# A change to a kernel

A Trainium2 kernel in raw Bass. Each change is traced through the code before it is run; then its result is given, and at the end why.

## The inputs

From the reference program:

~~~python
D_MODEL = 1024
BATCH = 1
SEQ = 256
DEPTH = 2
GRID_W = 64
CTX_LEN = 256
N_MIXERS = 4
HEAD_DIM = 64
ATTN_SCALE = HEAD_DIM ** -0.5
ROPE_THETA = 10000.0
NORM_EPS = 1e-6
Q_BLOCK = 128
N_MOD = 6
DA_HEADS = D_MODEL // (2 * HEAD_DIM)
NA_HEADS = D_MODEL // HEAD_DIM
NA_ROWS_MAX = 8
NA_COLS = 16
LRU_WIDTH = D_MODEL
LRU_BLOCK = 256
LRU_BLOCKS = LRU_WIDTH // LRU_BLOCK
LRU_CONV = 4
LRU_C = 8.0
GQA_Q_HEADS = D_MODEL // HEAD_DIM
GQA_KV_HEADS = GQA_Q_HEADS // 4
D_FF = 4 * D_MODEL
N_FOX = 6
N_DSA = 5
N_SB = 5
N_IDX_HEADS = 8
IDX_DIM = 64
TOPK_MAX = 256
N_MEM = 256
N_CA_HEADS = 4
CA_HEAD_DIM = 128
D_FF_2 = 2816
N_BRANCH = 3
HALF_STEP = 0.5
FGATE_BIAS_OFFSET = 3.0
FOX_W = N_FOX * HEAD_DIM
DSA_W = N_DSA * HEAD_DIM
SB_W = N_SB * HEAD_DIM
CA_W = N_CA_HEADS * CA_HEAD_DIM
IN_SPLITS = (3 * FOX_W, N_FOX, 3 * DSA_W, N_IDX_HEADS * IDX_DIM, IDX_DIM, N_IDX_HEADS, 3 * SB_W, N_BRANCH * D_MODEL)
_drawn_inputs = setup_inputs
def setup_inputs(seed=0):
    out = dict(first_inputs(seed))
    for name, value in second_inputs(seed + 1).items():
        if name != "x":
            out[name + "_2"] = value
    return out
def setup_inputs(seed=0):
    import zlib
    import numpy as np
    out = dict(_drawn_inputs(seed))
    spreads = {}
    factors = {'norm1_g': 6.374,
     'norm2_g': 3.005,
     'a_q_norm_g': 8.0,
     'a_k_norm_g': 8.0,
     'a_lambda_q1': 4.54,
     'a_lambda_k1': 5.833,
     'a_lambda_q2': 4.504,
     'a_lambda_k2': 5.464,
     'a_subln_g': 5.749,
     'b_q_norm_g': 8.0,
     'b_k_norm_g': 8.0,
     'b_rpb': 8.0,
     'ffn1_norm_2': 4.157,
     'mix_norm_2': 2.883,
     'b_fgate_2': 49.704,
     'ca_norm_2': 8.0,
     'mem_norm_2': 8.0,
     'ffn2_norm_2': 5.457,
     'final_norm_2': 7.895}
    for name, (base, spread) in spreads.items():
        noise = np.random.default_rng([zlib.crc32(name.encode()), seed]).standard_normal(out[name].shape)
        drawn = base * np.exp(spread * noise) if base else spread * noise
        out[name] = jnp.asarray(drawn.astype(out[name].dtype))
    for name, factor in factors.items():
        out[name] = (out[name] * factor).astype(out[name].dtype)
    return out
~~~

## The kernel

This version passes the check below. Parts that the changes do not touch are left out, as marked.

~~~python
import math
from contextlib import ExitStack
import numpy as np
import concourse.bass as bass
from concourse import mybir
F32 = mybir.dt.float32
F32R = mybir.dt.float32r
I32 = mybir.dt.int32
ALU = mybir.AluOpType
ACT = mybir.ActivationFunctionType
P = 128
D = 1024
KT = D // P
S = 256
CTX = slice(0, S)
LAT = slice(S, 2 * S)
ALL = slice(0, 2 * S)
DEPTH = 2
HEAD = 64
GRID_W = 64
FF1 = 4 * D
FF2 = 2816
N_MOD = 6
# ... lines 24 to 32 left out
RPB_R, RPB_C = 2 * NA_ROWS_MAX - 1, 2 * NA_COLS - 1
N_FOX, N_DSA, N_SB, N_IDX = 6, 5, 5, 8
# ... lines 35 to 50 left out
RING = 3
SPLIT = 2
# ... lines 53 to 68 left out
def constant_pack():
# ... lines 70 to 111 left out
    half = HEAD // 2
# ... lines 113 to 121 left out
        assert key not in self.where, key
# ... lines 123 to 127 left out
    def nth(self, key):
        return self.where[key] + 1
# ... lines 130 to 137 left out
    def more(self, sem, n=1):
        self.count[sem.name] = self.count.get(sem.name, 0) + n
        return self.count[sem.name]
# ... lines 141 to 147 left out
def head_norm(i, lag):
    h, rest = divmod(i - lag, 4)
    return h if rest == 0 and 0 <= h < DA_HEADS else None
def stick_step(i, lag):
    h, rest = divmod(i - lag, 2)
# ... lines 153 to 172 left out
def program(nc, I, out):
    ctx = ExitStack()
    with ctx:
        start = (nc.sbuf_base + 31) // 32 * 32
        here, where = [start], {}
        ctx.enter_context(nc.sbuf_tensor("arena", [P, ARENA // 4], F32))
# ... lines 179 to 187 left out
        def sem(name):
            sems[name] = ctx.enter_context(nc.semaphore(name))
            return sems[name]
        XT = place("XT", [P, KT, 2 * S])
        HTh = place("HTh", [P, KT, 2 * S], F32R)
        HTl = place("HTl", [P, KT, 2 * S], F32R)
# ... lines 194 to 205 left out
        MOD = place("MOD", [P, DEPTH, N_MOD * KT, 2])
        AM = place("AM", [P, 2, KT, 2])
        gq = place("gq", [P, 6])
        lamt = place("lamt", [P, 8])
        bfg = place("bfg", [P, DEPTH, N_FOX])
        RS = place("RS", [P, 2 * S])
        RM = place("RM", [P, S])
        XQ = place("XQ", [P, 2, 2 * S])
        T12 = place("T12", [P, 2, S])
        T1, T2 = T12[:, 0, :], T12[:, 1, :]
        NT = T12[:, :, :].rearrange("p a b -> p (a b)")
        Lb = place("Lb", [P, 4, 512])
        Pb = place("Pb", [P, 6, 512])
        PT = place("PT", [P, 2, 512])
        TMP = place("TMP", [P, 2, 512])
# ... lines 221 to 224 left out
        rs = place("rs", [P, 3, 2])
        rr = place("rr", [P, 3, 2])
# ... lines 227 to 261 left out
        M = G[:, 0:KT, :]
# ... lines 263 to 269 left out
        def bias_rows(c):
            out = []
            for t in range(2):
                for r in range(2):
                    at = 4 * c * RPB_R * RPB_C + (NA_ROWS_MAX - 1 - 2 * t - r) * RPB_C + NA_COLS - 1
                    for h in range(4):
                        src = bass.AP(tensor=I["b_rpb"].tensor, offset=at + h * RPB_R * RPB_C - (GRID_W - 1),
                                      ap=[[1, GRID_W], [RPB_C, S // GRID_W], [1, GRID_W]])
                        dst = bias[c][(1 - r) * GRID_W:(2 - r) * GRID_W, t, h, :].rearrange("p (a b) -> p a b", b=GRID_W)
                        out.append((dst, src))
            return out
# ... lines 281 to 283 left out
        O_AT = {"fox": 0, "dsa": 3, "sb": 6, "near": 0, "mem": 0}
# ... lines 285 to 287 left out
        a_full, a_free = sem("a_full"), sem("a_free")
        v_full, v_free = sem("v_full"), sem("v_free")
        A, V = Pool(pa, a_full, a_free), Pool(pv, v_full, v_free)
# ... lines 291 to 296 left out
        lo_ready = sem("lo_ready")
# ... lines 298 to 305 left out
        bias_late = [sem(f"bias_late{i}") for i in range(2)]
        bias_ok = sem("bias_ok")
        c_zero = sem("c_zero")
        c_ready = sem("c_ready")
        sq_ready = sem("sq_ready")
        h_ready = sem("h_ready")
# ... lines 312 to 317 stand in the diff
        lam_p = sem("lam_p")
        lam_e = sem("lam_e")
        pos_in = sem("pos_in")
        fb_ready = sem("fb_ready")
        ang_ok = sem("ang_ok")
# ... lines 323 to 328 stand in the diff
        z_dif = sem("z_dif")
        silu_ready = sem("silu_ready")
        log_ready = sem("log_ready")
# ... lines 332 to 340 left out
        blocks = []
# ... lines 342 to 350 left out
        def columns_of_modulation(m):
            layer, n = later_modulation(m)
            return I["w_mod"][layer], n * 256
        def first_weights(i):
            w = I["a_w_qkv" if i == 0 else "b_w_qkv"][0]
            if i == 0:
# ... lines 357 to 359 left out
                for n in range(12):
                    if n < 11:
                        columns(w, (n + 1) * 256, 256)
                    for src, c in later[2 * n:2 * n + 2] if n < 8 else later[8 + n:9 + n]:
                        columns(src, c, 256, False)
                for src, c in later[QK_MOD:]:
                    columns(src, c, 256, False)
# ... lines 367 to 372 stand in the diff
                    by_columns(I["w_mlp1"][i], c * n, (c + 1) * n)
                if c:
                    by_columns(I["w_mlp2"][i][(c - 1) * n:c * n], 0, D, SLOT // CHUNK)
        def ffn_weights(gu, down):
# ... lines 377 to 379 left out
            half = FF2 // 2
            for n in range(KT):
                for r in range(2):
                    columns(down[r * half:(r + 1) * half], n * P, P)
# ... lines 384 to 390 left out
        def second_weights(l):
# ... lines 392 to 409 left out
            head_out(I["w_sb_out_2"][l], N_SB, slice(HEAD, P))
            by_columns(I["w_out_2"][l], 0, D)
            by_columns(I["ca_w_kv_2"][l], 0, 2 * CA_W)
# ... lines 413 to 418 stand in the diff
            second_weights(l)
        splits = [i for i, b in enumerate(blocks) if b[0]]
        raws = [i for i, b in enumerate(blocks) if not b[0]]
        def loaded(i):
            return 16 * sum(len(blocks[j][3]) for j in range(i % RING, i + 1, RING))
        def halves_of(i):
            _, tiles, width, parts = blocks[i]
# ... lines 426 to 464 left out
        for name, key in (("norm1", "norm1_g"), ("norm2", "norm2_g"), ("bmod", "b_mod"), ("ffn1", "ffn1_norm_2"),
                          ("mix", "mix_norm_2"), ("ca", "ca_norm_2"), ("mem", "mem_norm_2"), ("ffn2", "ffn2_norm_2"),
                          ("subln", "a_subln_g")):
            put_rows(name, I[key].rearrange("l (k p) -> (l k) p", p=P))
        put_rows("final", I["final_norm_2"].rearrange("(k p) -> k p", p=P))
        for name, key in (("aq", "a_q_norm_g"), ("ak", "a_k_norm_g"), ("bq", "b_q_norm_g"), ("bk", "b_k_norm_g")):
# ... lines 471 to 479 left out
        def _(pe):
# ... lines 481 to 528 left out
            def ht(cols_):
                return lambda k: (HTh[:, k, cols_], HTl[:, k, cols_])
# ... lines 531 to 534 left out
            def linear(pool, key, n0, offsets, x, N, ready=False, rows=lambda k: slice(0, P), tile_ready=lo_ready):
                wh, wl = split_slot()
                tiles = wh.shape[1]
                def weight(k, c):
                    return wh[rows(k), k, c:c + P], wl[rows(k), k, c:c + P]
# ... lines 540 to 546 left out
            def side_by_side(keys, N, tiles, weight, x, tile_ready=lo_ready):
                banks = []
                for pool, key in keys:
                    if pool.taken():
                        pe.wait_ge(pool.free, pool.taken())
                    banks.append(pool.take(key))
                for k in range(tiles):
                    pe.wait_ge(tile_ready, seen.more(tile_ready))
                    for j, (pool, key) in enumerate(keys):
                        m = passes(banks[j][:, 0:N], weight(k, j), x(k), k == 0, k == tiles - 1)
                        if k == tiles - 1:
                            m.then_inc(pool.full, 1)
# ... lines 559 to 570 left out
            def norm(key, tcols):
                N = tcols.stop - tcols.start
                group(A, key, lambda b: b[:, 0:N],
                      [(C("ones")[:, 0:P], squares(k)[:, 0:N], lambda: pe.wait_ge(sq_ready, seen.more(sq_ready)))
                       for k in range(KT)])
# ... lines 576 to 619 left out
            def next_modulation(n):
                if n < LATER_MOD:
                    condition_rows(A, ("modr", n))
                if n:
                    pe.wait_ge(a_free, A.nth(("modr", n - 1)))
                    if A.taken():
                        pe.wait_ge(a_free, A.taken())
# ... lines 627 to 630 left out
            def attention(tag, kind, todo, scores, values, dv, o_rows, also=lambda i: None):
                for i in range(len(todo) + 3):
# ... lines 633 to 642 left out
                    if 0 <= i - 2 < len(todo):
                        u = i - 2
                        n = todo[u][2] // P
                        pe.wait_ge(pn_ready, seen.more(pn_ready))
                        if A.taken():
                            pe.wait_ge(a_free, A.taken())
                        b = A.take((tag, "T", u))
                        src = Pb[:, u % 3 * 2, :]
                        for t in range(n):
                            turn(b[:, t * P:(t + 1) * P], src[:, t * P:(t + 1) * P], a_full if t == n - 1 else None)
                    if i >= 3:
                        u = i - 3
                        h, qt, nk = todo[u]
                        pe.wait_ge(a_free, A.nth((tag, "T", u)))
# ... lines 657 to 664 left out
            def near_attention(tag):
                for s in range(len(NEAR_STEPS) + 3):
                    if s < len(NEAR_STEPS):
                        pair, t = NEAR_STEPS[s]
                        for m in range(2):
                            if V.taken():
                                pe.wait_ge(v_free, V.taken())
                            mm(V.take((tag, "S", s, m))[:, 0:512], Qn[sub(m), pair, t * P:(t + 1) * P],
# ... lines 673 to 679 stand in the diff
                            for k in range(4):
                                turn(b[:, k * P:(k + 1) * P], Pb[:, (s - 2) % 3 * 2 + m, k * P:(k + 1) * P],
                                     a_full if k == 3 else None)
                    if s >= 3:
                        pair, t = NEAR_STEPS[s - 3]
                        pe.wait_ge(a_free, A.nth((tag, "T", s - 3, 1)))
# ... lines 686 to 694 left out
            def first_layer(i):
                if i == 0:
                    modulation(0)
                else:
                    norm(("n1", i), ALL)
                tiles = qk_tiles(i)
                order = len(tiles)
                for j in range(order + 2):
                    if j < order:
                        if j % 2 == 0:
                            wh, wl = split_slot()
                            at = state["block"]
                        c = tiles[j][1]
# ... lines 708 to 717 stand in the diff
                            used(A, ("qk", i, j), at)
                    if 0 <= j - 1 < order:
                        c = tiles[j - 1][1]
                        n = c.stop - c.start
                        pe.wait_ge(a_free, A.nth(("qk", i, j - 1)))
# ... lines 723 to 725 left out
                    if j >= 2 and i == 0:
                        pe.wait_ge(qn_ready, seen.more(qn_ready))
                        group(V, ("qr", i, j - 2), lambda b: b[:, 0:S], [(C("pairs"), tiles[j - 2][0][:, LAT], None)])
# ... lines 729 to 734 left out
                if i == 0:
                    pe.wait_ge(q_ready, seen.more(q_ready, order))
                    todo = units("diff")
                    pe.wait_ge(a_free, A.nth((("v", i, 3), 3)))
# ... lines 739 to 753 left out
                    src = ht(ALL)
                else:
                    pe.wait_ge(qn_ready, seen.more(qn_ready, order))
                    pe.wait_ge(a_free, A.nth((("v", i, 3), 3)))
# ... lines 758 to 760 left out
                    src = quarters(lambda k: O_AT["near"] + k)
# ... lines 762 to 764 left out
                for c in range(FF1 // P // CHUNK + 1):
# ... lines 766 to 773 left out
                    if c:
                        pe.wait_ge(lo_ready, seen.more(lo_ready, CHUNK))
# ... lines 776 to 779 left out
            def ffn(l, which):
                tag = ("f", l, which)
                for j in range(FF2 // P):
                    wh, wl = split_slot()
                    keys = [(V, (tag, "g", j)), (V, (tag, "u", j))]
                    def weight(k, s):
                        return wh[:, k, s * P:(s + 1) * P], wl[:, k, s * P:(s + 1) * P]
# ... lines 787 to 794 left out
                half = FF2 // P // 2
# ... lines 796 to 964 left out
            for t in range(2):
                for half in range(2):
                    if A.taken():
                        pe.wait_ge(a_free, A.taken())
# ... lines 969 to 973 left out
        def _(act):
            seen = Seen()
            steps = [0]
            def step(ins):
                steps[0] += 1
                ins.then_inc(act_step, 1)
                act.wait_ge(act_step, steps[0])
            qn_base = [0]
            prepared = [0]
            def prepare(parts=(0, 1)):
                p = prepared[0]
                if p == len(splits):
                    return
                prepared[0] += parts[-1]
                i = splits[p]
                if parts[0] == 0:
                    act.wait_ge(w_ready[i % RING], loaded(i))
                    if p >= SPLIT:
                        full, value = done[splits[p - SPLIT]]
                        act.wait_ge(full, value)
                for half in parts:
                    for rows, a, b in halves_of(i)[half]:
                        ins = nc.scalar.activation(Wh[rows, p % SPLIT, a:b], ring[rows, i % RING, a:b], ACT.Copy)
                    ins.then_inc(w_hi, 1)
            def rounded(hi, t):
                act.wait_ge(t_ready, seen.more(t_ready))
                nc.scalar.activation(hi, t, ACT.Copy).then_inc(hi_ready, 1)
            def square(k, tcols, source):
                act.wait_ge(v_free, V.nth(source))
                nc.scalar.activation(squares(k)[:, 0:tcols.stop - tcols.start], XT[:, k, tcols], ACT.Square).then_inc(sq_ready, 1)
# ... lines 1004 to 1017 left out
            def inverse_root(root, mean, sums, count):
# ... lines 1019 to 1021 left out
                nc.scalar.activation(root, root, ACT.Exp, scale=-0.5).then_inc(a_free, 1)
            def shifted(shift, tcols, layer):
                for k in range(KT):
                    act.wait_ge(t_ready, seen.more(t_ready))
                    for half, w in halves(tcols):
                        ins = nc.scalar.activation(HTh[:, k, half], TMP[:, k % 2, half], ACT.Identity,
                                                   bias=MOD[:, layer, shift * KT + k, w:w + 1])
                    ins.then_inc(hi_ready, 1)
            def norm(key, tcols, root, shift=None, mean=XQ[:, 0, :], split=False, layer=0, rest=False):
                N = tcols.stop - tcols.start
                act.wait_ge(a_full, A.nth(key))
                b = A.bank(key)
                inverse_root(root[:, 0:N], mean[:, 0:N], b[:, 0:N], D)
# ... lines 1035 to 1042 stand in the diff
            def halves(tcols):
                return [x for x in ((CTX, 1), (LAT, 0)) if tcols in (x[0], ALL)]
            def copy(key, dst, src, scale=1.0, func=ACT.Copy):
                act.wait_ge(a_full, A.nth(key))
                b = A.bank(key)
                nc.scalar.activation(dst, src(b), func, scale=scale).then_inc(a_free, 1)
            def next_modulation(n):
                if n < LATER_MOD:
                    copy(("modr", n), modtwo[:, n % 2, :], lambda b: b[:, 0:256])
                if n:
                    act.wait_ge(a_full, A.nth(("modt", n - 1)))
                    b = A.bank(("modt", n - 1))
                    layer, block = later_modulation(n - 1)
                    for j in range(2):
                        t = 2 * block + j
                        ins = nc.scalar.activation(MOD[:, layer, t, :], b[:, 2 * j:2 * j + 2], ACT.Identity,
                                                   bias=col("bmod", layer * N_MOD * KT + t))
                    ins.then_inc(a_free, 1)
            def attention(tag, kind, todo, also=lambda i: None, after=lambda i: None):
                maps = 2 if kind == "diff" else 1
                for i in range(len(todo) + 2):
                    if i < len(todo):
                        n = todo[i][2]
                        for m in range(maps):
                            act.wait_ge(v_free, V.nth((tag, "S", i, m)))
                            nc.scalar.activation(Pb[:, i % 3 * 2 + m, 0:n], Lb[:, i % 2 * 2 + m, 0:n], ACT.Exp,
                                                 bias=nm[:, i % 2, m:m + 1], scale=-1.0,
                                                 accum_out=rs[:, i % 3, m:m + 1]).then_inc(p_ready, 1)
# ... lines 1071 to 1076 left out
            def near_attention(tag):
                for s in range(len(NEAR_STEPS) + 2):
                    if s < len(NEAR_STEPS):
                        for m in range(2):
                            act.wait_ge(v_free, V.nth((tag, "S", s, m)))
                            nc.scalar.activation(Pb[:, s % 3 * 2 + m, :], Lb[:, s % 2 * 2 + m, :], ACT.Exp,
                                                 bias=nm[:, s % 2, m:m + 1], scale=-1.0,
                                                 accum_out=rs[:, s % 3, m:m + 1]).then_inc(p_ready, 1)
# ... lines 1085 to 1087 left out
            def first_layer(i):
                if i == 0:
                    log_exp_table()
                    for k in range(KT):
                        square(k, ALL, ("x", k))
                    norm(("n1", i), ALL, RS)
                    for _ in range(SPLIT):
# ... lines 1095 to 1101 stand in the diff
                        dst, c, _ = tiles[t]
                        n = c.stop - c.start
                        act.wait_ge(a_full, A.nth(("qk", i, t)))
                        b = A.bank(("qk", i, t))
                        made = backward(b[:, 0:n]) if i and t < KT else b[:, 0:n]
                        nc.scalar.activation(dst[:, 0:n], made, ACT.Copy)
                        nc.scalar.activation(SQ[:, t % 2, 0:n], made, ACT.Square).then_inc(a_free, 1)
                        if t % 2:
                            prepare()
                    if j >= 1:
                        c = tiles[j - 1][1]
                        n = c.stop - c.start
                        act.wait_ge(a_full, A.nth(("qs", i, j - 1)))
                        b = A.bank(("qs", i, j - 1))
# ... lines 1116 to 1121 stand in the diff
                for n in range(4):
                    for t in range(4):
                        copy((("v", i, n), t), Va[:, t, n * 256:(n + 1) * 256], lambda b: b[:, 0:256])
# ... lines 1125 to 1128 left out
                if i == 0:
                    todo = units("diff")
                    def head_norms(step_):
# ... lines 1132 to 1136 left out
                        if h is not None:
                            act.wait_ge(a_full, A.nth(("os", i, h)))
                            b = A.bank(("os", i, h))
                            inverse_root(RQ[:, h % 2, :], XQ[:, h % 2, :], b[:, 0:512], P)
# ... lines 1141 to 1147 left out
                        if h is not None:
                            rounded(HTh[:, h, :], TMP[:, h % 2, :])
                    attention(("att", i), "diff", todo, head_norms)
                    for step_ in range(len(todo) + 2, HEAD_NORM_STEPS):
# ... lines 1152 to 1160 stand in the diff
                    square_block(("o", i), n, 2, tc)
                norm(("n2", i), tc, RS, 3, layer=i, rest=True)
                for c in range(FF1 // P // CHUNK + 1):
                    if i == DEPTH - 1 and c == MEMORY_CHUNK + 1:
                        for k in range(KT):
                            square(k, CTX, ("m", k))
                        norm(("nm",), CTX, RM, None, SQ[:, 0, :])
                    if c < FF1 // P // CHUNK:
                        if c >= 2:
                            act.wait_ge(v_full, V.nth((("dn", i, c - 2), KT - 1)))
                        for j in range(CHUNK):
                            copy((("up", i), c * CHUNK + j), XQ[:, j % 2, 0:N], lambda b: b[:, 0:N], 1.0, ACT.Relu)
# ... lines 1173 to 1253 left out
                pairs_of((tag, "qk"), [x[:, t, :] for x, t in pair_tiles(q, k)], lambda j: SCALE if j < 3 else 1.0)
# ... lines 1255 to 1334 left out
            src = [I[x][0].rearrange("(t p) d -> p t d", p=P) for x in ("ctx", "x")]
# ... lines 1336 to 1359 left out
        def _(dve):
            seen = Seen()
            steps = [0]
            v = nc.vector
            def step(ins):
                steps[0] += 1
                ins.then_inc(dve_step, 1)
                dve.wait_ge(dve_step, steps[0])
            def halves(tcols):
                return [x for x in ((CTX, 1), (LAT, 0)) if tcols in (x[0], ALL)]
            def copy_in(key, dst, src, lo=None):
                dve.wait_ge(v_full, V.nth(key))
                b = V.bank(key)
                ins = v.tensor_copy(dst, src(b))
                if lo is not None:
                    step(ins)
                    ins = v.tensor_tensor(lo, src(b), dst.bitcast(F32), ALU.subtract)
                ins.then_inc(v_free, 1)
            prepared = [0]
            def prepare(parts=(0, 1)):
                p = prepared[0]
                if p == len(splits):
                    return
                prepared[0] += parts[-1]
                i = splits[p]
                for half in parts:
                    dve.wait_ge(w_hi, 2 * p + half + 1)
                    for rows, a, b in halves_of(i)[half]:
                        ins = v.tensor_tensor(Wl[rows, p % SPLIT, a:b], ring[rows, i % RING, a:b],
                                              Wh[rows, p % SPLIT, a:b].bitcast(F32), ALU.subtract)
                    ins.then_inc(w_split, 1)
            def rest(hi, lo, t):
# ... lines 1392 to 1434 left out
            def newton(r, x, t):
                step(v.scalar_tensor_tensor(t, r, -0.5, r, ALU.mult, ALU.mult))
                step(v.tensor_tensor(t, t, x, ALU.mult))
                step(v.scalar_tensor_tensor(r, t, 1.5, r, ALU.add, ALU.mult))
# ... lines 1439 to 1441 left out
            def normed(terms, shift):
                for k in range(KT + 1):
                    if k < KT:
                        for half, gain, r in terms:
                            ins = v.scalar_tensor_tensor(TMP[:, k % 2, half], XT[:, k, half], gain(k), r, ALU.mult, ALU.mult)
                        ins.then_inc(t_ready, 1)
                    if k:
                        j = k - 1
                        dve.wait_ge(hi_ready, seen.more(hi_ready))
                        for half, _, _ in terms:
                            t, hi = TMP[:, j % 2, half], HTh[:, j, half].bitcast(F32)
                            ins = v.scalar_tensor_tensor(HTl[:, j, half], t, shift(j, half), hi, ALU.add, ALU.subtract)
                        ins.then_inc(lo_ready, 1)
                        dve.wait_ge(lo_ready, seen.more(lo_ready))
# ... lines 1456 to 1467 left out
            def norm(key, name, k0):
                root(key, RS, S)
                normed_quarters(LAT, lambda k: col(name, k0 + k), RS[:, 0:S], X_AT)
# ... lines 1471 to 1481 left out
            def residual(keys, factor, tiles=range(KT), per_block=0):
                for k in tiles:
                    dve.wait_ge(v_full, V.nth(keys(k)))
                    b = V.bank(keys(k))
                    v.scalar_tensor_tensor(XT[:, k, LAT], b[:, 0:S], factor, XT[:, k, LAT],
                                           ALU.mult, ALU.add).then_inc(v_free, 1)
# ... lines 1488 to 1492 left out
            def attention(tag, kind, todo, mask, scale, o_dst, also=lambda i: None):
                maps = 2 if kind == "diff" else 1
                for i in range(len(todo) + 3):
                    if i < len(todo):
                        n = todo[i][2]
                        for m in range(maps):
# ... lines 1499 to 1501 left out
                            v.tensor_tensor_reduce(Lb[:, i % 2 * 2 + m, 0:n], b[:, 0:n], mask(*todo[i]), -scale, -NEG,
                                                   ALU.add, ALU.min, nm[:, i % 2, m:m + 1]).then_inc(v_free, 1)
                    if 0 <= i - 1 < len(todo):
# ... lines 1505 to 1509 left out
                        if maps == 1:
                            v.tensor_scalar(p0, p0, rr[:, u % 3, 0:1], None, ALU.mult).then_inc(pn_ready, 1)
                        else:
                            step(v.tensor_tensor(rr[:, u % 3, 1:2], rr[:, u % 3, 1:2], lamt[:, 5:6], ALU.mult))
                            step(v.tensor_scalar(p0, p0, rr[:, u % 3, 0:1], None, ALU.mult))
                            v.scalar_tensor_tensor(p0, Pb[:, u % 3 * 2 + 1, 0:n], rr[:, u % 3, 1:2], p0,
                                                   ALU.mult, ALU.add).then_inc(pn_ready, 1)
# ... lines 1517 to 1523 left out
            def near_attention(tag):
                for s in range(len(NEAR_STEPS) + 3):
                    if s < len(NEAR_STEPS):
# ... lines 1527 to 1529 left out
                        for m in range(2):
# ... lines 1531 to 1535 left out
                            step(v.tensor_tensor_reduce(Lb[:, at, CTX], b[:, CTX], zeros(S), -1.0, -NEG,
                                                        ALU.add, ALU.min, first))
                            v.tensor_tensor_reduce(Lb[:, at, LAT], b[:, LAT], bias[h // 4][:, t, h % 4, :], -1.0, first,
# ... lines 1539 to 1545 stand in the diff
                        copy_in((tag, "O", s - 3), quarter(HTh, j)[:, t * P:(t + 1) * P],
                                lambda b: backward(b[:, 0:P]), quarter(HTl, j)[:, t * P:(t + 1) * P])
            def two_heads(at):
                def place_of(h, t):
                    r, q = sub(h), slice(t * P, (t + 1) * P)
                    return r, quarter(HTh, at + h // 2)[r, q], quarter(HTl, at + h // 2)[r, q]
                return place_of
            def rotated(x, m, key, cos, sin):
                step(v.tensor_tensor(T1[0:m, :], x, cos[0:m, :], ALU.mult))
                dve.wait_ge(v_full, V.nth(key))
                b = V.bank(key)
                v.tensor_tensor(T2[0:m, :], b[0:m, 0:S], sin[0:m, :], ALU.mult).then_inc(v_free, 1)
                dve.wait_ge(v_free, V.nth(key))
                v.tensor_tensor(x, T1[0:m, :], T2[0:m, :], ALU.add).then_inc(q_ready, 1)
                dve.wait_ge(q_ready, seen.more(q_ready))
            def first_layer(i):
                if i == 0:
                    modulation()
# ... lines 1564 to 1579 stand in the diff
                        x, c, which = tiles[j]
                        n = c.stop - c.start
                        if j % 2:
                            prepare()
                        r = RQ[:, j % 2, 0:n]
                        dve.wait_ge(a_free, A.nth(("qs", i, j)))
                        newton(r, XQ[:, j % 2, 0:n], NT[:, 0:n])
                        g = gq[:, 2 * i + (which == "k"):2 * i + (which == "k") + 1]
                        v.scalar_tensor_tensor(x[:, 0:n], x[:, 0:n], g, r, ALU.mult, ALU.mult).then_inc(qn_ready, 1)
                        dve.wait_ge(qn_ready, seen.more(qn_ready))
                    if i == 0 and j >= 1:
                        rotated(tiles[j - 1][0][:, LAT], P, ("qr", i, j - 1), C("cos"), C("sin"))
                for _ in range(4 if i else 2):
                    prepare()
                if i == 0:
                    todo = units("diff")
                    def head_norms(step_):
                        h = head_norm(step_, 10)
                        if h is not None:
                            r = RQ[:, h % 2, :]
                            dve.wait_ge(a_free, A.nth(("os", i, h)))
# ... lines 1601 to 1613 left out
                    dve.wait_ge(a_free, A.nth(("modt", LATER_MOD - 1)))
# ... lines 1615 to 1622 left out
                for c in range(FF1 // P // CHUNK + 1):
# ... lines 1624 to 1627 left out
                    if c < FF1 // P // CHUNK:
                        for j in range(CHUNK):
                            key = (("up", i), c * CHUNK + j)
                            t = TMP[:, j % 2, 0:N]
                            dve.wait_ge(a_free, A.nth(key))
                            v.tensor_tensor(t, XQ[:, j % 2, 0:N], XQ[:, j % 2, 0:N], ALU.mult).then_inc(t_ready, 1)
# ... lines 1634 to 1643 left out
            def scaled(name, l, k):
                v.tensor_scalar(TMP[:, k % 2, 0:S], XT[:, k, LAT], col(name, l * KT + k), None, ALU.mult).then_inc(t_ready, 1)
# ... lines 1646 to 1701 left out
            def merge(l, br, blocks_=range(2)):
                dve.wait_ge(g_ready, 3 * l + br + 1)
                for n in [4 * c + j for c in blocks_ for j in range(4)]:
# ... lines 1705 to 1707 left out
                    dst = M[:, n, :] if br == 0 else T12[:, n % 2, :]
# ... lines 1709 to 1719 left out
            def mixer(l):
# ... lines 1721 to 1725 left out
                for t in range(2):
                    dve.wait_ge(a_free, A.nth((("fv", l, 1), t)))
                    ins = v.tensor_tensor(fga[:, t, :], fga[:, t, :], bfg[:, l, :], ALU.add)
# ... lines 1729 to 1742 left out
                def index(n):
                    for t, h in index_steps(n):
# ... lines 1745 to 1748 left out
                        if h == 0:
                            ins = v.tensor_scalar(s, x, wix[:, t, h:h + 1], None, ALU.mult)
                        else:
                            ins = v.scalar_tensor_tensor(s, x, wix[:, t, h:h + 1], s, ALU.mult, ALU.add)
# ... lines 1753 to 1757 left out
                for j in range(3):
                    prepare()
                    if j == 0:
                        copy_in(("cum", l), cum, lambda b: b[0:N_FOX, 0:S])
                        dve.wait_ge(v_free, V.nth(("cum", l)))
                        for h in range(N_FOX):
                            ins = v.tensor_scalar(cumh[:, h, :], cum, C("ident")[0:N_FOX, h:h + 1], None, ALU.mult)
# ... lines 1765 to 1811 left out
                dve.wait_ge(a_free, A.nth((("g", l), GATE_TILES - 1)))
# ... lines 1813 to 1859 left out
            root(("fin",), RS, S)
            for k in range(KT):
                v.scalar_tensor_tensor(HTf[:, k, LAT], XT[:, k, LAT], col("final", k), RS[:, 0:S],
                                       ALU.mult, ALU.mult).then_inc(h_ready, 1)
        @block.gpsimd
        def _(pool):
# ... lines 1866 to 1871 stand in the diff
            for j, name in enumerate(("a_lambda_q1", "a_lambda_k1", "a_lambda_q2", "a_lambda_k2")):
                pool.dma_start(lamv[:, j, :], spread(I[name], [[1, HEAD]])).then_inc(small_in, 16)
# ... lines 1874 to 1879 stand in the diff
                pool.wait_ge(bias_in, (c + 1) * 16 * 16)
                for n in range(8):
# ... lines 1882 to 1890 stand in the diff
                    for n in range(s % 4 * 2, s % 4 * 2 + 2):
                        mask_columns(2 + s // 4, n)
            pool.wait_ge(v_free, V.nth((("att", 1), "O", len(NEAR_STEPS) - 1)))
            pool.dma_start(posi[:, :], spread(I["positions_2"], [[1, S]])).then_inc(pos_in, 16)
            pool.dma_start(memtok[:, :, :], I["mem_2"][0].rearrange("(t p) d -> p t d", p=P)).then_inc(mem_in, 16)
            for l in range(DEPTH):
                for step_ in range(STICK_STEPS):
                    h = stick_step(step_, 3)
                    if h is not None:
                        z = Z[:, h % 3, :]
                        pool.wait_ge(z_dif, l * N_SB + h + 1)
                        nc.gpsimd.tensor_tensor(z, z, C("before"), ALU.mult).then_inc(z_one, 1)
                    h = stick_step(step_, 6)
                    if h is not None:
                        w = TMP[:, h % 2, :]
                        pool.wait_ge(z_exp, l * N_SB + h + 1)
                        nc.gpsimd.tensor_tensor(w, w, C("before"), ALU.mult).then_inc(z_att, 1)
                for n in range(KT):
                    pool.wait_ge(m_hi, l * KT + n + 1)
                    nc.gpsimd.tensor_tensor(quarter(HTl, M_AT[n]), TMP[:, n % 2, 0:S],
                                            quarter(HTh, M_AT[n]).bitcast(F32), ALU.subtract).then_inc(m_ready, 1)
        @block.sync
        def _(sp):
            sp.dma_start(con[:, 0:P], I["pack"][:, 0:P]).then_inc(ident_in, 16)
            sp.dma_start(rowc[0:KT, 0, :], I["c"].rearrange("l (k p) -> (l k) p", p=P)).then_inc(cond_in, 16)
            sp.dma_start(rowc[KT:2 * KT, 0, :], I["c_ctx"].rearrange("(k p) -> k p", p=P)).then_inc(cond_in, 16)
            for i, (_, tiles, width, parts) in enumerate(blocks):
                if i >= RING:
                    if blocks[i - RING][0]:
                        sp.wait_ge(w_split, 2 * (splits.index(i - RING) + 1))
                    else:
                        full, value = done[i - RING]
                        sp.wait_ge(full, value)
# ... lines 1924 to 1929 stand in the diff
_INS = ["x", "c", "ctx", "c_ctx", "norm1_g", "norm2_g", "w_mod", "b_mod", "w_mlp1", "w_mlp2", "a_w_qkv", "a_q_norm_g",
        "a_k_norm_g", "a_lambda_q1", "a_lambda_k1", "a_lambda_q2", "a_lambda_k2", "a_subln_g", "a_w_o", "b_w_qkv",
        "b_q_norm_g", "b_k_norm_g", "b_rpb", "b_w_o", "mem_2", "positions_2", "ffn1_norm_2", "ffn1_w_gu_2",
# ... lines 1933 to 1950 left out
~~~

## The check

Each version is built for the chip and then run in the instruction-level simulator with its race detector on. The run must end, and the outputs must be finite and agree with the reference within bounds. A version can fail by a data race, a semaphore race, a deadlock, NaN or inf, wrong values, a read of memory that it has not written, or a refusal by the build. The simulator fills memory that was never written with NaN and refuses most reads of bytes that still belong to an earlier tile. The race detector takes semaphore waits and drains, with what follows from them, as order. Queue order serves between TensorE's matmuls and transposes, except in the row-tile case below; on another engine it does not order a compute instruction's write after an earlier compute instruction's read, whatever the distance. It also counts as data races, when nothing orders them, two engines on one PSUM bank and 32-partition quadrant, reads included; two matmuls from different row tiles of one tiling mode into one bank and quadrant; and two Pool instructions in which different Q7 cores both read or both write the same 16 partitions, the cores being counted from each operand's start partition. A wait on an engine's compute instruction covers its earlier compute instructions. Most reads of SBUF or PSUM bytes last written under another tensor's name are refused, padding included.

## Change 1, to the kernel above

~~~diff
--- before.py
+++ after.py
@@ -312,6 +312,7 @@
         qn_ready = sem("qn_ready")
         q_ready = sem("q_ready")
         rr_ready = sem("rr_ready")
+        dv_ready = sem("dv_ready")
         p_ready = sem("p_ready")
         pn_ready = sem("pn_ready")
         o_sq = sem("o_sq")
@@ -323,6 +324,11 @@
         rope_ok = sem("rope_ok")
         fe_ready = sem("fe_ready")
         f_ready = sem("f_ready")
+        am_ready = sem("am_ready")
+        pool_step = sem("pool_step")
+        ct_ready = sem("ct_ready")
+        ch_rounded = sem("ch_rounded")
+        cl_ready = sem("cl_ready")
         ix_used = sem("ix_used")
         ch_ready = sem("ch_ready")
         g_ready = sem("g_ready")
@@ -367,6 +373,8 @@
             else:
                 by_columns(w, 0, 3 * D)
             by_columns(I["a_w_o" if i == 0 else "b_w_o"][0], 0, D)
+            if i == 1:
+                late_bias.append(len(blocks))
             n = CHUNK * P
             for c in range(FF1 // n + 1):
                 if c < FF1 // n:
@@ -413,6 +421,7 @@
             by_columns(I["ca_w_q_2"][l], 0, CA_W)
             by_columns(I["ca_w_o_2"][l], 0, D, 512)
             ffn_weights(I["ffn2_w_gu_2"][l], I["ffn2_w_down_2"][l])
+        late_bias = []
         for i in range(DEPTH):
             first_weights(i)
         for l in range(DEPTH):
@@ -673,7 +682,8 @@
                                Ka[sub(m), pair, 0:512], True, True, v_full)
                     if 0 <= s - 2 < len(NEAR_STEPS):
                         for m in range(2):
-                            pe.wait_ge(pn_ready, seen.more(pn_ready))
+                            ready = pn_ready if m else dv_ready
+                            pe.wait_ge(ready, seen.more(ready))
                             if A.taken():
                                 pe.wait_ge(a_free, A.taken())
                             b = A.take((tag, "T", s - 2, m))
@@ -708,10 +718,10 @@
                         n = c.stop - c.start
                         def weight(k, f):
                             return wh[:, k, f * P:(f + 1) * P], wl[:, k, f * P:(f + 1) * P]
-                        if i and j == KT:
-                            pe.wait_ge(lo_ready, seen.more(lo_ready, KT))
                         if j == 0:
                             side_by_side([(A, ("qk", i, 0)), (A, ("qk", i, 1))], n, KT, weight, ht(c))
+                        elif i and j == KT:
+                            side_by_side([(A, ("qk", i, j))], n, KT, lambda k, f: weight(k, j % 2), ht(c), cl_ready)
                         elif j > 1:
                             group3(A, ("qk", i, j), lambda b: b[:, 0:n], [(weight(k, j % 2), ht(c)(k)) for k in range(KT)])
                         if j % 2:
@@ -1035,8 +1045,7 @@
                 if rest:
                     prepare((1,))
                 if shift is not None:
-                    for part in (LAT, CTX) if key == ("n1", 1) else (tcols,):
-                        shifted(shift, part, layer)
+                    shifted(shift, LAT if key == ("n1", 1) else tcols, layer)
                 elif split:
                     for k in range(KT):
                         rounded(quarter(HTh, X_AT + k), TMP[:, k % 2, 0:S])
@@ -1095,7 +1104,7 @@
                         prepare()
                     shifted(0, ALL, i)
                 else:
-                    norm(("n1", i), ALL, RS, 0, layer=i, rest=True)
+                    norm(("n1", i), ALL, RS, 0, mean=PT[:, 1, :], layer=i, rest=True)
                 tiles = qk_tiles(i)
                 for j in range(len(tiles) + 1):
                     for t in ((0, 1) if j == 0 else (j,) if 1 < j < len(tiles) else ()):
@@ -1116,6 +1125,9 @@
                         if j >= 3:
                             act.wait_ge(qn_ready, qn_base[0] + j - 2)
                         inverse_root(RQ[:, (j - 1) % 2, 0:n], XQ[:, (j - 1) % 2, 0:n], b[:, 0:n], HEAD)
+                    if i and 1 <= j <= KT:
+                        act.wait_ge(ct_ready, j)
+                        nc.scalar.activation(HTh[:, j - 1, CTX], TMP[:, (j - 1) % 2, CTX], ACT.Copy).then_inc(ch_rounded, 1)
                     if i == 0 and j < len(tiles):
                         next_modulation(j)
                 qn_base[0] += len(tiles)
@@ -1152,9 +1164,6 @@
                         head_norms(step_)
                     N, tc = 512, ALL
                 else:
-                    for c in (2, 3):
-                        for dst, src in bias_rows(c):
-                            nc.scalar.dma_start(dst, src).then_inc(bias_late[c - 2], 16)
                     near_attention(("att", i))
                     N, tc = S, LAT
                 for n in range(4):
@@ -1539,7 +1548,10 @@
                                                    ALU.add, ALU.min, nm[:, s % 2, m:m + 1]).then_inc(v_free, 1)
                     if 0 <= s - 1 < len(NEAR_STEPS):
                         dve.wait_ge(p_ready, seen.more(p_ready, 2))
-                        v.reciprocal(rr[:, (s - 1) % 3, :], rs[:, (s - 1) % 3, :]).then_inc(rr_ready, 1)
+                        u = (s - 1) % 3
+                        v.reciprocal(rr[:, u, :], rs[:, u, :]).then_inc(rr_ready, 1)
+                        dve.wait_ge(rr_ready, seen.more(rr_ready))
+                        v.tensor_scalar(Pb[:, 2 * u, :], Pb[:, 2 * u, :], rr[:, u, 0:1], None, ALU.mult).then_inc(dv_ready, 1)
                     if s >= 3:
                         pair, t = NEAR_STEPS[s - 3]
                         j = O_AT["near"] + pair
@@ -1564,16 +1576,14 @@
                     gains(0, 0)
                 else:
                     gains(1, 0, 1)
+                    v.tensor_copy(gq[:, 5:6], gq[:, 4:5]).then_inc(am_ready, 1)
                 if i == 0:
                     norm_mod(("n1", i), ALL, 0, i)
                 else:
                     dve.wait_ge(a_free, A.nth(("n1", i)))
-                    for part in (LAT, CTX):
-                        newton(RS[:, part], XQ[:, 0, part], NT[:, part])
-                        normed([(part, lambda k: AM[:, 0, k, int(part == CTX):int(part == CTX) + 1], RS[:, part])],
-                               lambda k, half: MOD[:, i, k, int(half == CTX):int(half == CTX) + 1])
-                        if part == LAT:
-                            prepare((1,))
+                    newton(RS[:, LAT], PT[:, 1, LAT], NT[:, LAT])
+                    normed([(LAT, lambda k: AM[:, 0, k, 0:1], RS[:, LAT])], lambda k, half: MOD[:, i, k, 0:1])
+                    prepare((1,))
                 tiles = qk_tiles(i)
                 for j in range(len(tiles) + 1):
                     if j < len(tiles):
@@ -1866,6 +1876,32 @@
             def mask_columns(c, n):
                 x = bias[c][:, n // 4, n % 4, :]
                 nc.gpsimd.tensor_tensor(x, x, C("ncol"), ALU.add).then_inc(bias_ok, 1)
+            steps = [0]
+            def step(ins):
+                steps[0] += 1
+                ins.then_inc(pool_step, 1)
+                pool.wait_ge(pool_step, steps[0])
+            def context_norm():
+                r, x, t = RS[:, CTX], PT[:, 1, CTX], PT[:, 0, CTX]
+                g = nc.gpsimd
+                pool.wait_ge(am_ready, 1)
+                pool.wait_ge(a_free, A.nth(("n1", 1)))
+                step(g.tensor_tensor(t, r, r, ALU.mult))
+                step(g.tensor_tensor(t, t, x, ALU.mult))
+                step(g.tensor_scalar(t, t, -0.5, 1.5, ALU.mult, ALU.add))
+                step(g.tensor_tensor(r, r, t, ALU.mult))
+                for k in range(KT + 1):
+                    if k < KT:
+                        u = TMP[:, k % 2, CTX]
+                        if k >= 2:
+                            pool.wait_ge(cl_ready, k - 1)
+                        step(g.tensor_tensor(u, XT[:, k, CTX], r, ALU.mult))
+                        g.tensor_scalar(u, u, AM[:, 0, k, 1:2], MOD[:, 1, k, 1:2], ALU.mult, ALU.add).then_inc(ct_ready, 1)
+                    if k:
+                        j = k - 1
+                        pool.wait_ge(ch_rounded, k)
+                        g.tensor_tensor(HTl[:, j, CTX], TMP[:, j % 2, CTX], HTh[:, j, CTX].bitcast(F32),
+                                        ALU.subtract).then_inc(cl_ready, 1)
             nc.gpsimd.memset(cT, 0.0).then_inc(c_zero, 1)
             for tile, p0, n, lo, hi, src in row_loads:
                 pool.dma_start(rowt[p0:p0 + n, tile, lo:hi], src).then_inc(rows_in, 16)
@@ -1874,6 +1910,7 @@
             pool.dma_start(bfg[:, :, :], spread(I["b_fgate_2"], [[N_FOX, DEPTH], [1, N_FOX]])).then_inc(small_in, 16)
             pool.wait_ge(const_in, 16)
             pool.wait_ge(v_free, V.nth((("dn", 0, FF1 // P // CHUNK - 1), KT - 1)))
+            context_norm()
             for c in range(2):
                 for dst, src in bias_rows(c):
                     pool.dma_start(dst, src).then_inc(bias_in, 16)
@@ -1882,9 +1919,8 @@
                     mask_columns(c, n)
             for s in range(len(NEAR_STEPS)):
                 pool.wait_ge(rr_ready, s + 1)
-                for m in range(2):
-                    p = Pb[:, s % 3 * 2 + m, :]
-                    nc.gpsimd.tensor_scalar(p, p, rr[:, s % 3, m:m + 1], None, ALU.mult).then_inc(pn_ready, 1)
+                p = Pb[:, s % 3 * 2 + 1, :]
+                nc.gpsimd.tensor_scalar(p, p, rr[:, s % 3, 1:2], None, ALU.mult).then_inc(pn_ready, 1)
                 if s in (0, 4):
                     pool.wait_ge(bias_late[s // 4], 16 * 16)
                 if s < 8:
@@ -1924,6 +1960,11 @@
                 slot = ring[:, i % RING, 0:tiles * width].rearrange("p (t n) -> p t n", n=width)
                 for t0, m, c0, n, rows, src in parts:
                     sp.dma_start(slot[rows, t0:t0 + m, c0:c0 + n], src).then_inc(w_ready[i % RING], 16)
+                if i in late_bias:
+                    sp.wait_ge(a_full, A.nth((("v", 1, 3), 3)))
+                    for c in (2, 3):
+                        for dst, src in bias_rows(c):
+                            sp.dma_start(dst, src).then_inc(bias_late[c - 2], 16)
             sp.wait_ge(a_free, A.nth(("out", 1, 1)))
             sp.dma_start(out[0].rearrange("(t p) d -> p t d", p=P), otok[:, :, :]).then_inc(out_done, 16)
             sp.wait_ge(out_done, 16)
~~~

### Trace

1. The diff in order.
 - New semaphores: `dv_ready`, `am_ready`, `pool_step`, `ct_ready`, `ch_rounded`, `cl_ready`.
 - `late_bias` notes the index of the block that follows `b_w_o`.
 - PE near attention: the m = 0 transpose waits on `dv_ready`, m = 1 on `pn_ready`.
 - PE first layer: the `lo_ready` wait at j == KT goes; that tile runs through `side_by_side` with `cl_ready`.
 - ACT norm: `shifted` covers LAT alone for ("n1", 1); its mean moves from `XQ[:, 0, :]` to `PT[:, 1, :]`.
 - ACT qk loop: for 1 <= j <= KT it waits `ct_ready` j and rounds `HTh[:, j - 1, CTX]`.
 - ACT drops the late bias DMAs; SP issues them after a wait on `a_full`.
 - DVE near attention scales `Pb[:, 2 * u, :]`; Pool keeps only the m = 1 map.
 - DVE first layer: an `am_ready` copy in `gq`; Newton and `normed` for LAT only.
 - Pool: `context_norm()` does the CTX half with `RS`, `PT`, `TMP`, `HTl`.

2. Build order of `late_bias`. It is read inside `first_weights` when i == 1, and `late_bias = []` stands before the loop that calls it. The recorded `len(blocks)` is the next block to be appended, the first MLP block of layer 1. It closes.

3. Counts of the LAT half. DVE's `normed` now runs once for layer 1: `t_ready` +8, `lo_ready` +8, against +16 before. ACT's `shifted` loops k over 8 tiles and takes 8 `t_ready`, giving 8 `hi_ready`; DVE takes 8. PE at j == 0 waits `lo_ready` eight times inside `side_by_side`, and the extra wait of KT is gone. DVE's own wait in `normed` also counts 8. All sides agree.

4. Does Pool read finished inputs? It waits `v_free` at ("dn", 0, last), so DVE's layer 0 residuals into XT are covered. Then `am_ready` 1 comes from a DVE copy after `gains(1, 0, 1)`, and a wait on an engine's compute instruction covers its earlier compute instructions, so AM is complete. `a_free` at ("n1", 1) comes from ACT's last root instruction, so RS, `PT[:, 1, :]` and ACT's older MOD writes are covered. Whether `gq[:, 4:5]` holds a value, and who uses column 5, is in lines left out.

5. Arithmetic of the Pool Newton step. t = r·r, t·x, t·(-0.5) + 1.5, r·t: the same as DVE's `newton`. Each is passed through `step`, so the next Pool instruction waits for completion. The slices are `CTX` for Pool and `LAT` for DVE in RS, PT, TMP and HTl, so the two engines do not overlap. Moving the mean out of `XQ[:, 0, :]` matters because the qk loop reuses XQ; PT is not written in the printed part of that loop. Operands are all SBUF float32, which Pool may access; the Trainium skill's GPSIMD page bars PSUM only.

6. Pool's tile loop by hand.
 - k = 0: u = `TMP[:, 0, CTX]`, scaled, `ct_ready` 1.
 - k = 1: `TMP[:, 1, CTX]`, `ct_ready` 2; then it waits `ch_rounded` 1, writes `HTl[:, 0, CTX]`, `cl_ready` 1.
 - k = 2: waits `cl_ready` 1, then `ct_ready` 3; waits `ch_rounded` 2, then `cl_ready` 2.
 - k = 7: `ct_ready` 8; waits `ch_rounded` 7; `cl_ready` 7.
 - k = 8: no new tile; waits `ch_rounded` 8, then writes `HTl[:, 7, CTX]` and gives `cl_ready` 8.
 So `cl_ready` 8 needs the eighth rounding by ACT, and nothing else increments `ch_rounded`.

7. ACT's loop by hand for i = 1. At j = 0 it waits qk 0 and qk 1. At j = 1 no qk tile is taken (neither 0 nor 1 < j); it waits qs 0, then `ct_ready` 1 and gives `ch_rounded` 1. At j = 4 it waits `a_full` for qk 4, then qs 3, then `ct_ready` 4 and gives `ch_rounded` 4. At j = 7 it waits qk 7, qs 6, and gives `ch_rounded` 7. At j = 8 the tuple is `(j,)` because 1 < 8 < len(tiles): the old code had an `i and j == KT` case inside `if j < order`, so there is a ninth tile, the first that needs both halves. ACT there meets `act.wait_ge(a_full, A.nth(("qk", i, t)))` with t = 8 first, and only further down in the same iteration `act.wait_ge(ct_ready, j)` and the rounding that gives `ch_rounded` 8.

8. Can qk 8 be finished before that rounding? PE at j == KT runs `side_by_side([(A, ("qk", i, j))], n, KT, ..., cl_ready)`. For k = 0 to 7 it issues `pe.wait_ge(tile_ready, seen.more(tile_ready))`, with values 1 to 8. The increment `m.then_inc(pool.full, 1)` hangs on the last tile, k == 7, after the wait for `cl_ready` 8. So `a_full` for qk 8 needs `cl_ready` 8.

9. Could `a_full` reach the same value by another group? `A.nth` is the take position plus one and each group increments `a_full` once. PE issues its groups in program order; all later A groups, qs 7 among them, stand behind the qk 8 group on PE's queue, which is itself held at the eighth wait. Only groups before qk 8 have counted, so the semaphore stays one short. The loop is therefore closed:
 - ACT waits for `a_full` of qk 8;
 - PE's qk 8 waits for `cl_ready` 8;
 - Pool's `cl_ready` 8 waits for `ch_rounded` 8;
 - ACT gives `ch_rounded` 8 only after its wait.
 No slack in an engine queue helps, since the wait stands ahead of the rounding in ACT's own stream. The rounding of tile 7 would have had to be issued one iteration earlier.

10. Remaining places, briefly. Near attention: DVE waits `rr_ready` on itself before scaling map 0, then `dv_ready`; Pool waits `rr_ready` s + 1 and scales map 1; PE picks `pn_ready if m else dv_ready`, eight steps each matching. The two maps are different Pb rows. SP's late bias waits `a_full` of ("v", 1, 3) tile 3, a group behind qk 8 on PE, so it is never reached. The later reuse of `TMP[:, :, 0:N]` in the MLP sits behind the PE wait on `cl_ready`.

11. Weighing. The accesses before the stop are split by CTX and LAT and ordered by `am_ready`, `a_free` and `ct_ready`, so no earlier race shows in the printed lines. The cycle in steps 7 to 9 holds on every schedule, at the first K tile of layer 1. The forecast is that ACT, PE and Pool stand still there and the run never ends.

Verdict before the run: it deadlocks (chance of passing: 3 in 100).

### Result

The version deadlocked.

~~~text
DeadlockException: Deadlock detected!
simulate(): machine quiescent with 18 timeline(s) still parked — deadlock:
  Core 0: PE waits for PL, PL waits for ACT, ACT waits for PE.
  Core 0: PE is stuck at I-4390 (Matmult, kernel.py:518): cl_ready (Se
~~~

## Trying a fix

Steps 7 to 9 found this cycle: PE's stuck Matmult on `cl_ready` is qk 8, PL waits for the eighth `ch_rounded`, and ACT waits for qk 8's `a_full`. The repair rounds tile j in iteration j, putting the eighth rounding at j = 7, before that wait.

~~~diff
--- before.py
+++ after.py
@@ -1126,7 +1126,7 @@
                             act.wait_ge(qn_ready, qn_base[0] + j - 2)
                         inverse_root(RQ[:, (j - 1) % 2, 0:n], XQ[:, (j - 1) % 2, 0:n], b[:, 0:n], HEAD)
-                    if i and 1 <= j <= KT:
-                        act.wait_ge(ct_ready, j)
-                        nc.scalar.activation(HTh[:, j - 1, CTX], TMP[:, (j - 1) % 2, CTX], ACT.Copy).then_inc(ch_rounded, 1)
+                    if i and j < KT:
+                        act.wait_ge(ct_ready, j + 1)
+                        nc.scalar.activation(HTh[:, j, CTX], TMP[:, j % 2, CTX], ACT.Copy).then_inc(ch_rounded, 1)
                     if i == 0 and j < len(tiles):
                         next_modulation(j)
~~~

ACT still rounds eight tiles, now at j = 0 to 7. Its wait for `ct_ready` j + 1 needs at most `cl_ready` j - 1, hence `ch_rounded` j - 1, already given. Pool can then give `cl_ready` 8 and release qk 8. Buffers and counts stay the same. The main risk is code the deadlock hid: SP's earlier late-bias DMAs may overlap a use in left-out lines, or the ring order may stall. Chance of passing: 77 in 100.

The patched version passed the check.

The run confirms that the cycle is gone and that nothing it hid fails the check, the late bias DMAs that the forecast feared included; the patched version was not run on a chip. The patch cures the fault. It gives up some slack: in iterations 0 to 7 ACT now needs `ct_ready` j + 1, a tile more than before. The block could also stand, unchanged, ahead of the `for t` loop.

## Why change 1 failed

A wait in ACT's stream holds everything that ACT issues after it, so whatever work of ACT's own a wait depends on has to be issued ahead of it. The rule comes from the code. Before the change, `shifted` rounded both halves inside `norm`, ahead of ACT's whole qk loop. A chip would hang as well; the Trainium skill's page on debugging hangs lists an unsatisfiable set of semaphore waits as a cause (not run).

The trace in hindsight. The forecast was right. Steps 7 and 8 decided it, and step 9 closes the other way out of the wait. Its closing remark that the rounding "would have had to be issued one iteration earlier" is too narrow: the head of the same iteration, ahead of the `a_full` wait, would do, since `ct_ready` 8 needs no more than `ch_rounded` 6.

Step 5 is inexact in "all SBUF float32": `HTl`, which Pool's subtract writes, is placed as `F32R`. Step 10 is unsupported in "eight steps each matching": the code loops over `len(NEAR_STEPS)`, whose length is not printed, and `if s in (0, 4)` together with `if s < 8` only shows which steps have mask work. The 16 heads, two to a pair, over two query tiles point to sixteen steps. The pairing holds for any length, one increment of each semaphore per step.

Step 7's ninth tile is an inference from the old `j == KT` case, since `qk_tiles` is left out; the deadlock confirms it. The patched version supports step 11's finding of no race in the `CTX` and `LAT` split.

To carry over. When a producer's last step is interleaved into a consumer engine's loop, run the iteration in which the first full use falls, and check that the engine issues that step before it waits for a result which needs it.
